# A change to a kernel

A Trainium2 kernel in raw Bass. Each change is traced through the code before it is run; then its result is given, and at the end why.

## The inputs

From the reference program:

~~~python
D_MODEL = 1024
BATCH = 1
SEQ = 256
DEPTH = 2
DEC_BATCH = 8
DEC_SEQ = 8
PAST_LEN = 256
PAGE_SIZE = 128
N_RET_LAYERS = DEPTH // 2
N_MOBA_LAYERS = DEPTH - N_RET_LAYERS
RET_HEADS = 4
RET_DK = D_MODEL // RET_HEADS
RET_DV = 2 * RET_DK
RET_VW = RET_HEADS * RET_DV
RET_CHUNK = 128
ROPE_BASE = 10000.0
MOBA_HEADS = 8
MOBA_HD = D_MODEL // MOBA_HEADS
MOBA_W = MOBA_HEADS * MOBA_HD
MOBA_BLOCK = 256
MOBA_TOPK = 3
MOBA_Q_BLOCK = 64
REL_BUCKETS = 32
REL_MAX_DIST = 128
EPS = 1e-6
kernel_name = "yoco_retention_moba_step"
_drawn_inputs = setup_inputs
def setup_inputs(seed: int = 0) -> dict:
    key = jax.random.key(seed)
    ks = jax.random.split(key, 20)
    n_pages = PAST_LEN // PAGE_SIZE
    n_used = DEC_BATCH * n_pages
    n_phys = n_used + n_used // 4
    def nrm(k, shape, scale):
        return jax.random.normal(k, shape, jnp.float32) * scale
    def gain(k, shape):
        return 1.0 + 0.02 * jax.random.normal(k, shape, jnp.float32)
    ret_in_w = 2 * RET_HEADS * RET_DK + 2 * RET_VW
    return {
        "x_prompt": nrm(ks[0], (BATCH, SEQ, D_MODEL), 1.0),
        "x_sample": nrm(ks[1], (DEC_BATCH, DEC_SEQ, D_MODEL), 1.0),
        "state_ret": nrm(ks[2], (N_RET_LAYERS, DEC_BATCH, RET_HEADS, RET_DK, RET_DV), RET_DK ** -0.5),
        "cache_k": nrm(ks[3], (n_phys, PAGE_SIZE, MOBA_HEADS, MOBA_HD), 1.0),
        "cache_v": nrm(ks[4], (n_phys, PAGE_SIZE, MOBA_HEADS, MOBA_HD), 1.0),
        "page_table": jax.random.permutation(ks[5], n_phys)[:n_used].reshape(DEC_BATCH, n_pages).astype(jnp.int32),
        "ret_norm_w": gain(ks[6], (N_RET_LAYERS, D_MODEL)),
        "ret_w_in": nrm(ks[7], (N_RET_LAYERS, D_MODEL, ret_in_w), D_MODEL ** -0.5),
        "ret_gn_w": gain(ks[8], (N_RET_LAYERS, RET_HEADS, RET_DV)),
        "ret_w_out": nrm(ks[9], (N_RET_LAYERS, RET_VW, D_MODEL), RET_VW ** -0.5),
        "kv_norm_w": gain(ks[10], (D_MODEL,)),
        "w_kv": nrm(ks[11], (D_MODEL, 2 * MOBA_W), D_MODEL ** -0.5),
        "k_norm_w": gain(ks[12], (MOBA_HD,)),
        "moba_norm_w": gain(ks[13], (N_MOBA_LAYERS, D_MODEL)),
        "moba_w_in": nrm(ks[14], (N_MOBA_LAYERS, D_MODEL, 2 * MOBA_W), D_MODEL ** -0.5),
        "q_norm_w": gain(ks[15], (N_MOBA_LAYERS, MOBA_HD)),
        "moba_w_out": nrm(ks[16], (N_MOBA_LAYERS, MOBA_W, D_MODEL), MOBA_W ** -0.5),
        "rel_bias": nrm(ks[17], (REL_BUCKETS, MOBA_HEADS), 0.5),
    }
def setup_inputs(seed=0):
    import zlib
    import numpy as np
    out = dict(_drawn_inputs(seed))
    spreads = {}
    factors = {'ret_gn_w': 5.472,
     'kv_norm_w': 2.907,
     'k_norm_w': 3.073,
     'moba_norm_w': 8.0,
     'q_norm_w': 8.0}
    for name, (base, spread) in spreads.items():
        noise = np.random.default_rng([zlib.crc32(name.encode()), seed]).standard_normal(out[name].shape)
        drawn = base * np.exp(spread * noise) if base else spread * noise
        out[name] = __import__('jax').numpy.asarray(drawn.astype(out[name].dtype))
    for name, factor in factors.items():
        out[name] = (out[name] * factor).astype(out[name].dtype)
    return out
~~~

## The kernel

This version passes the check below. Parts that the changes do not touch are left out, as marked.

~~~python
import math
from contextlib import ExitStack
import numpy as np
import concourse.bass as bass
from concourse import mybir
F32 = mybir.dt.float32
F32R = mybir.dt.float32r
I32 = mybir.dt.int32
ALU = mybir.AluOpType
ACT = mybir.ActivationFunctionType
AX = mybir.AxisListType
P = 128
D = 1024
KT = D // P
TP, TS = 256, 64
T = TP + TS
NSEQ, NEW = 8, 8
RH, DK, DV = 4, 256, 512
MH, HD = 8, 128
PAST, PAGE = 256, 128
NPG = PAST // PAGE
EPS = 1e-6
MASKED = -1e30
# ... lines 24 to 27 left out
NCP = 4
FAR = PAST + NEW - 1
LINE = 392
TOK = [(0, P), (P, P), (TP, TS)]
# ... lines 32 to 36 left out
C_KDP = C_QD + RH * TS
# ... lines 38 to 42 left out
def shape_constants():
# ... lines 44 to 48 left out
    scale = DK ** -0.5
# ... lines 50 to 55 left out
    same = (t[:, None] // NEW == t[None, :] // NEW) & (t[None, :] >= t[:, None])
# ... lines 57 to 59 left out
    for tile in range(2):
        tok = tile * P + np.arange(P)
        c[:, C_KDP + tile * RH:C_KDP + (tile + 1) * RH] = np.exp((TP - 1 - tok)[:, None] * lg[None, :]) * scale
    c[:TS, C_KDS:C_KDS + RH] = np.exp((NEW - 1 - t % NEW)[:, None] * lg[None, :]) * scale
# ... lines 64 to 70 stand in the diff
    big = exact + (np.log(n / np.float32(exact)) / np.float32(math.log(MAX_DIST / exact))
                   * np.float32(BUCKETS - exact)).astype(np.int32)
# ... lines 73 to 75 left out
def make_schedule():
    chunks, steps, use, used = [], [], {}, [0] * 8
    def fill(bank, *key):
        use[(*key, bank)] = used[bank]
        used[bank] += 1
    tiles = [0]
    def chunk(kind, a, b, gaps):
        c = len(chunks)
        chunks.append((kind, a, b))
        steps.append(("CHUNK", c))
        for i in range(TILES[kind]):
            j = tiles[0]
            tiles[0] += 1
            fill(j % 3, "TILE", c, i)
            steps.append(("TILE", c, i, j % 3))
            for s in gaps[i] if i < len(gaps) else []:
                add(*s)
# ... lines 93 to 99 stand in the diff
        for b in banks[s[0]]:
# ... lines 101 to 106 stand in the diff
    for kt in range(KT):
        fill(kt, "X", kt)
# ... lines 109 to 126 left out
    for n, at in enumerate((0, 1, 2, 3, 4, 5, 6, 7)):
        g[at] += u[n]
    for n, step in enumerate(([("FX", 3), ("GNA", 3), ("SG", 3)], [("SS", 3)], [("SR", 3)], [("SM", 3)], [("SH", 3)])):
# ... lines 130 to 144 left out
    for kt in range(KT + 1):
        g[1 + (kt + 1) // 2].append(("NB", kt))
# ... lines 147 to 176 stand in the diff
    return chunks, steps, use
def build(nc, a):
    chunks, steps, use = make_schedule()
    nchunks = len(chunks)
    ctx = ExitStack()
    with ctx:
        def sb(name, shape, dt=F32, stack=ctx):
            return stack.enter_context(nc.sbuf_tensor(name, shape, dt))
        def sem(name):
            return ctx.enter_context(nc.semaphore(name))
# ... lines 187 to 190 left out
        xn_hi = sb("xn_hi", [P, KT, T + TS], F32R)
        xn_lo = sb("xn_lo", [P, KT, T], F32R)
# ... lines 193 to 200 stand in the diff
        rms = sb("rms", [P, 4])
        half = sb("half", [TS, 256])
        knw = sb("knw", [P, HD])
        pages = sb("pages", [1, NSEQ * NPG], I32)
        W_RET, W_KV, W_MOBA, W_GN, W_Q = 0, 8, 16, 24, 40
# ... lines 206 to 239 left out
        def mb(name, shape, dt=F32):
            return sb(name, shape, dt, moba)
        cache = mb("cache", [P, NCP, D])
# ... lines 243 to 271 stand in the diff
        k_rows = nc.dram_tensor("k_rows", (NSEQ, 4, NEW, DK), F32, kind="Internal").ap()
        one_line = nc.dram_tensor("bias_line", (MH, LINE), F32, kind="Internal").ap()
        scratch = nc.dram_tensor("bias_lines", (P, MH, LINE), F32, kind="Internal").ap()
        x_loaded = [sem(f"x_loaded{t}") for t in range(3)]
        const_loaded, cst_loaded = sem("const_loaded"), sem("cst_loaded")
# ... lines 277 to 280 left out
        bank_read = [sem(f"bank_read{i}") for i in range(8)]
# ... lines 282 to 284 left out
        x_hi_done, x_lo_done = sem("x_hi_done"), sem("x_lo_done")
# ... lines 286 to 292 left out
        gated_done = sem("gated_done")
        y_done, y_hi_done, y_lo_done = sem("y_done"), sem("y_hi_done"), sem("y_lo_done")
        fin_stored = sem("fin_stored")
        st_loaded = [sem(f"st_loaded{i}") for i in range(NST)]
        st_stored = [sem(f"st_stored{i}") for i in range(NST)]
# ... lines 298 to 304 stand in the diff
        pv_done = sem("pv_done")
        kss_done = sem("kss_done")
        rows_stored = [sem("rows_stored0"), sem("rows_stored1")]
        sa_max, sa_exp, sa_done = sem("sa_max"), sem("sa_exp"), sem("sa_done")
        a_max, a_exp, a_done = sem("a_max"), sem("a_exp"), sem("a_done")
# ... lines 310 to 313 left out
        class Steps:
# ... lines 315 to 319 left out
            def wait(self):
                self.eng.wait_ge(self.s, self.n)
        def await_free(pe, b, *key):
            if use[(*key, b)]:
                pe.wait_ge(bank_read[b], use[(*key, b)])
        def await_full(eng, b, *key):
            eng.wait_ge(bank_full[b], use[(*key, b)] + 1)
        def await_read(eng, b, *key):
            eng.wait_ge(bank_read[b], use[(*key, b)] + 1)
# ... lines 329 to 338 stand in the diff
            eng.wait_ge(fin_stored, 16 * RH)
            eng.wait_ge(y_lo_done, RH)
# ... lines 341 to 351 left out
        def chunk_source(c):
            kind, h, i = chunks[c]
            if kind[0] == "r" and kind != "ro":
                col = {"rq": h * DK, "rk": RH * DK + h * DK, "rv": 2 * RH * DK + h * DV + i * 256,
# ... lines 356 to 373 left out
        k_out, v_out, y_out = out_rows("k"), out_rows("v"), out_rows("y")
        block = ctx.enter_context(nc.Block())
# ... lines 376 to 381 stand in the diff
            def load_chunk(c):
                if c >= nchunks:
# ... lines 384 to 408 left out
            def load_page(n):
                m, vals = n % 16, n >= 16
                if n >= 16 + NCP:
                    sp.wait_ge(pv_done, n - 15 - NCP)
                elif n >= NCP:
                    await_full(sp, 4, "KP", n - NCP)
                page = sp.value_load(pages[0:1, m:m + 1], min_val=0, max_val=a["cache_k"].shape[0] - 1)
                src = a["cache_v"] if vals else a["cache_k"]
                sp.dma_start(cache[:, n % NCP, :], src[bass.ds(page, 1)].rearrange("o p h d -> p (o h d)"))\
                    .then_inc(cache_loaded[n % NCP], 16)
# ... lines 419 to 433 left out
            for step in steps:
# ... lines 435 to 488 left out
                elif kind == "UP":
                    pair = 4 * step[1] + step[2]
# ... lines 491 to 502 left out
                elif kind == "ME" and 1 <= step[1] <= NCP:
                    if step[1] == 1:
# ... lines 505 to 530 stand in the diff
                        await_read(sp, *tile_use("mk", 3 * c + t))
                    for t, (c0, m) in enumerate(TOK):
# ... lines 533 to 550 stand in the diff
                        await_read(sp, *tile_use("mo", 3 * c + t))
                        sp.dma_start(y_out[t][:, 256 * c:256 * c + 256], rows[0:m, c % 2, t, :])\
# ... lines 553 to 558 left out
            sp.wait_ge(stored, n_stored[0])
        @block.tensor
# ... lines 561 to 577 stand in the diff
                tiles = [(i, b)]
                if c == 0:
                    if i == 1:
                        return
                    tiles = [(0, b), (1, tile_use("rq", 1)[0])]
                    await_free(pe, *tile_use("rq", 1))
# ... lines 584 to 589 left out
                    x_hi, x_lo = ym_hi, ym_lo
                if kind == "ro":
# ... lines 592 to 598 stand in the diff
                for k in range(nk):
                    if i == 0 and k == nk // 2:
                        pe.wait_ge(w_lo_done, 2 * c + 2)
                    if stacked:
                        for n, w in enumerate((hi, lo)):
                            mm = pe.matmul(bank[b][:, 0:256], xn_hi[:, k, TP:T + TS], w[:, k, :],
                                           start=k == 0 and n == 0, stop=k == nk - 1 and n == 1)
# ... lines 606 to 611 stand in the diff
                            c0, m = TOK[i]
                            mm = pe.matmul(bank[b][0:m, 0:256], x[:, k, c0:c0 + m], w[:, k, :], **flags)
                            continue
                        for tile, out in tiles:
# ... lines 616 to 624 stand in the diff
                        mm = pe.matmul(bank[b][0:m, P * k:P * k + P], xT[:, 2 * h + k, c0:c0 + m], ident,
# ... lines 626 to 628 left out
            for step in steps:
# ... lines 630 to 747 left out
                elif kind == "QS":
                    h = step[1]
                    pe.wait_ge(q_done, h + 1)
                    if h == 0:
                        await_free(pe, 7, "QSS")
# ... lines 753 to 755 left out
                    if h < MH - 1:
# ... lines 757 to 764 stand in the diff
                    n = step[1]
                    pe.wait_ge(cache_loaded[n % NCP], 16 * (n // NCP + 1))
# ... lines 767 to 773 left out
                elif kind == "KS":
                    n = step[1]
# ... lines 776 to 788 stand in the diff
                elif kind == "KX":
                    c = step[1]
                    for t in range(3):
                        await_read(pe, *tile_use("mk", 3 * c + t))
                    for i in range(2):
                        await_free(pe, 6 + i, *step)
                        for t, (c0, m) in enumerate(TOK):
# ... lines 796 to 817 stand in the diff
                    await_free(pe, 6, *step)
# ... lines 819 to 832 stand in the diff
                        await_read(pe, 6, "KX", 3)
                        await_read(pe, 7, "KX", 3)
                    await_free(pe, 3, *step)
# ... lines 836 to 852 left out
        def _(act):
# ... lines 854 to 871 left out
            for step in steps:
# ... lines 873 to 909 left out
                elif kind == "ST":
                    n = step[1]
                    act.wait_ge(x_lo_done, (8, 24, 24 + MH + 1)[n])
                    if n:
                        await_full(act, *tile_use(*(("rv", 23), ("mv", 11))[n - 1]))
                    act.activation(xn_hi[:, :, T:T + TS], xn_lo[:, :, TP:T].bitcast(F32), ACT.Copy).then_inc(stack_done, 1)
                elif kind == "ME":
                    head = step[1]
                    await_read(act, *tile_use("mq", head))
# ... lines 919 to 925 stand in the diff
                    done(act.activation(rms[:, 3:4], eps[:, 0:1], ACT.Sqrt))
# ... lines 927 to 986 left out
                            await_read(act, *tile_use("mk", nk - 2))
# ... lines 988 to 1053 left out
                elif kind == "QR":
                    await_full(act, 7, "QSS")
                    act.activation(rsq[:, :], bank[7][:, 0:20], ACT.Sqrt, bias=eps[:, 1:2]).then_inc(bank_read[7], 1)
                elif kind == "KP":
                    n = step[1]
                    await_full(act, 4, *step)
# ... lines 1060 to 1069 stand in the diff
                elif kind == "SA":
                    p = step[1]
                    act.wait_ge(sa_max, p + 1)
                    act.activation(ps[:, p % 2, :], ps[:, p % 2, :], ACT.Exp, bias=nmxs[:, p:p + 1],
                                   accum_out=dens[:, p:p + 1]).then_inc(sa_exp, 1)
# ... lines 1075 to 1082 stand in the diff
                    for n, cols in enumerate((slice(0, TP), slice(TP, TP + P))):
                        ins = act.activation(pp[:, h % 2, cols], pp[:, h % 2, cols], ACT.Exp, bias=nmx[:, h % 2, n:n + 1],
                                             accum_out=den[:, h % 2, n:n + 1])
                    ins.then_inc(a_exp, 1)
                elif kind == "B":
# ... lines 1088 to 1091 left out
                    act.activation(pt[:, h % 2, :], bank[4][:, 0:TP + P], ACT.Copy).then_inc(bank_read[4], 1)
                elif kind == "C":
                    h = step[1]
                    await_read(act, 6, *step)
                    if h == 0:
# ... lines 1097 to 1103 stand in the diff
        def _(dve):
            done = Steps(dve, dve_steps)
# ... lines 1106 to 1117 left out
            def upper_half(dst, b):
                n_half[0] += 1
                dve.wait_ge(half_done, n_half[0])
                return dve.tensor_tensor(dst, bank[b][0:TS, 0:256], half[:, :], ALU.add)
            nk = 0
            for step in steps:
# ... lines 1124 to 1173 left out
                    b = tile_use("mq", head)[0]
                    await_full(dve, *tile_use("mq", head))
# ... lines 1176 to 1178 left out
                elif kind == "TILE":
                    c, i, b = step[1:]
                    what, h, part = chunks[c]
                    if what == "ro":
# ... lines 1183 to 1186 left out
                        dve.tensor_tensor(xT[:, n, :], xT[:, n, :], bank[b][:, 0:T], ALU.add).then_inc(bank_read[b], 1)
                    elif what == "rv" and i == 2:
                        if h:
                            await_full(dve, 5, "OSI", h - 1)
# ... lines 1191 to 1197 stand in the diff
                    elif what == "mk":
                        m = TOK[i][1]
# ... lines 1200 to 1209 left out
                        for d in range(2):
                            ins = dve.scalar_tensor_tensor(rows[0:m, h % 2, i, P * d:P * d + P], src[0:m, P * d:P * d + P],
# ... lines 1212 to 1287 left out
                    dve.tensor_copy(ktc[:, n % 2, 0:4, :], bank[3][:, :].rearrange("p (h k) -> p h k", h=4))\
                        .then_inc(bank_read[3], 1)
# ... lines 1290 to 1310 stand in the diff
                    done.wait()
                    dve.tensor_scalar(ps[:, p % 2, :], ps[:, p % 2, :], dens[:, p:p + 1], None, ALU.mult).then_inc(sa_done, 1)
# ... lines 1313 to 1318 stand in the diff
                                             ALU.mult, ALU.add)
                    dve.scalar_tensor_tensor(pp[:, h % 2, TP:TP + P], bank[3][:, TP:TP + P], rsq[:, 2 * h:2 * h + 1],
                                             tb[:, h, P:TP], ALU.mult, ALU.add).then_inc(bank_read[3], 1)
# ... lines 1322 to 1330 left out
                elif kind == "C":
                    h = step[1]
# ... lines 1333 to 1347 stand in the diff
        def _(pool):
            done = Steps(pool, pool_steps)
# ... lines 1350 to 1354 left out
            for step in steps:
# ... lines 1356 to 1380 left out
                elif kind == "TILE" and chunks[step[1]][0] == "rv" and step[2] == 2:
                    h, part = chunks[step[1]][1:]
                    cols = slice(256 * part, 256 * part + 256)
# ... lines 1384 to 1386 left out
                elif kind == "KT":
# ... lines 1388 to 1392 left out
                    for d in range(2):
                        ins = pool.tensor_tensor(qz_at(d), qT[:, d, TP:T].rearrange("p (g j t) -> p g j t", g=2, j=4), dec,
                                                 ALU.mult)
# ... lines 1396 to 1402 stand in the diff
         ("k_sample", (NSEQ, NEW, MH, HD)), ("v_sample", (NSEQ, NEW, MH, HD))]
def kernel(**inputs):
# ... lines 1405 to 1418 left out
~~~

## The check

Each version is built for the chip and then run in the instruction-level simulator with its race detector on. The run must end, and the outputs must be finite and agree with the reference within bounds. A version can fail by a data race, a semaphore race, a deadlock, NaN or inf, wrong values, a read of memory that it has not written, or a refusal by the build. The simulator fills memory that was never written with NaN and refuses most reads of bytes that still belong to an earlier tile. The race detector takes semaphore waits and drains, with what follows from them, as order. Queue order serves between TensorE's matmuls and transposes, except in the row-tile case below; on another engine it does not order a compute instruction's write after an earlier compute instruction's read, whatever the distance. It also counts as data races, when nothing orders them, two engines on one PSUM bank and 32-partition quadrant, reads included; two matmuls from different row tiles of one tiling mode into one bank and quadrant; and two Pool instructions in which different Q7 cores both read or both write the same 16 partitions, the cores being counted from each operand's start partition. A wait on an engine's compute instruction covers its earlier compute instructions. Most reads of SBUF or PSUM bytes last written under another tensor's name are refused, padding included.

## Change 1, to the kernel above

~~~diff
--- before.py
+++ after.py
@@ -64,7 +64,8 @@
     quad, rest = np.arange(P) // 32, np.arange(P) % 32
     token = np.where(rest < 2 * NEW, 32 * (rest // NEW) + NEW * quad + rest % NEW, -1)
     c[:, C_SEL:C_SB] = token[:, None] == np.arange(TS)[None, :]
-    eye = np.concatenate([np.eye(P), np.ones((P, P))], axis=1)
+    own = np.arange(P)[:, None] % 32 // NEW == np.arange(4)[None, :]
+    eye = np.concatenate([np.eye(P), np.ones((P, P)), np.where(own, 0, MASKED)], axis=1)
     dist = FAR - np.arange(FAR + 1)
     exact = BUCKETS // 2
     n = np.maximum(dist, 1).astype(np.float32)
@@ -93,7 +94,7 @@
         steps.append(("ENDCHUNK", c))
     banks = {"KT": (3, 4), "SC": (5,), "OP": (6, 7), "SF": (3, 4), "OSI": (5,), "FX": (5,), "XC": (), "UP": (6, 7, 3, 4), "SS": (5,), "SR": (), "SG": (), "SM": (),
              "GNA": (), "SH": (), "BT": (6,), "NORM": (7,), "QS": (), "QSS": (7,), "QR": (), "KP": (3, 4), "KS": (),
-             "KX": (6, 7), "SN": (6,), "MB": (), "SA": (5,), "SB": (6,), "OSM": (7,), "PG": (),
+             "KX": (6, 7), "SN": (4,), "MB": (), "SE": (), "SA": (), "SB": (6,), "PV": (), "YT": (5,), "PG": (),
              "A": (3,), "B": (4,), "C": (6,), "W": (), "SQ": (), "NS": (), "RMS": (), "ME": (), "NB": (),
              "ST": (), "PN": ()}
     def add(*s):
@@ -101,6 +102,10 @@
             fill(b, *s)
         if s[0] == "XC" and s[2] == 0:
             fill(5, "UR", s[1])
+        if s[0] == "KS" and s[1] % 8 == 0:
+            fill(5, "PS", s[1] // 8)
+        if s == ("PV", 0):
+            fill(7, "OSM")
         steps.append(s)
     def states(h):
         return [[("XC", h, 0)], [("UP", h, 0)], [("UP", h, 1)], [], [], [("XC", h, 1)], [("UP", h, 2)], [("UP", h, 3)]]
@@ -147,30 +152,24 @@
     g[6].append(("ST", 1))
     for c in range(4):
         chunk("mq", c, 0, g[2 * c:2 * c + 2])
-    kp = []
-    for n in range(NSEQ * NPG):
-        lag = [("KS", n - 1)] if n else []
-        kp.append([("KP", n)] + lag)
-        if n % 4 == 0:
-            fill(5, "PS", n // 4)
-    kp.append([("KS", 15)])
-    kp[0] += [("QS", 6)]
-    kp[1] += [("QS", 7), ("QR",)]
+    kp = [[("QS", 6), ("QS", 7), ("QR",), ("KP", 0)], [("KP", 1), ("KS", 0)], [("KP", 2), ("KS", 1), ("KP", 3)],
+          [("KS", 2), ("KP", 4), ("KS", 3)], [("KP", 5), ("KS", 4)], [("KP", 6), ("KS", 5), ("KP", 7)],
+          [("KS", 6), ("KP", 8), ("KS", 7), ("SE",)], [("KP", 9), ("KS", 8)], [("KP", 10), ("KS", 9), ("KP", 11)],
+          [("KS", 10), ("KP", 12), ("KS", 11)], [("KP", 13), ("KS", 12)], [("KP", 14), ("KS", 13), ("KP", 15)]]
     for c in range(4):
         g = kp[3 * c:3 * c + 3]
         chunk("mk", c, 0, [g[0] + ([("KX", c - 1)] if c else []), g[1], g[2]])
-    chunk("mv", 0, 0, [kp[12] + [("KX", 3)], kp[13], kp[14]])
-    chunk("mv", 1, 0, [kp[15], kp[16] + [("SN",)], [("SA", 0)]])
-    chunk("mv", 2, 0, [[("SA", 1), ("SB", 0)], [("SA", 2), ("SB", 1)], [("SA", 3), ("SB", 2)]])
-    chunk("mv", 3, 0, [[("SB", 3), ("A", 0)], [("A", 1), ("B", 0)], [("A", 2), ("B", 1), ("PN",)]])
-    fill(7, "OSM")
+    chunk("mv", 0, 0, [[("KS", 14), ("KS", 15), ("KX", 3)], [("SN",), ("SA", 0)], [("SA", 1), ("SB", 0)]])
+    chunk("mv", 1, 0, [[("SB", 1), ("SA", 2)], [("PV", 0), ("SA", 3)], [("PV", 1), ("PV", 2)]])
+    chunk("mv", 2, 0, [[("PV", 3)], [("PV", 4)], [("PV", 5)]])
+    chunk("mv", 3, 0, [[("PV", 6), ("A", 0)], [("PV", 7), ("A", 1), ("B", 0)], [("SB", 2), ("A", 2), ("B", 1)]])
+    late = [[("SB", 3)], [("PV", 8), ("PV", 9)], [("PV", 10), ("PV", 11)], [("PV", 12), ("PV", 13)], [("PV", 14), ("PV", 15)],
+            [("PN",)], [("YT",)], [("PG",), ("ST", 2)]]
     for c in range(4):
         g = []
         for i in (2 * c, 2 * c + 1):
-            s = ([("A", i + 3)] if i + 3 < MH else []) + ([("B", i + 2)] if i + 2 < MH else []) + [("C", i)]
-            if i == 7:
-                s += [("PG",), ("ST", 2)]
-            g.append(s)
+            x = ([("A", i + 3)] if i + 3 < MH else []) + ([("B", i + 2)] if i + 2 < MH else []) + [("C", i)]
+            g.append(x + late[i] if i == 7 else late[i] + x)
         chunk("mg", c, 0, g)
     for c in range(4):
         chunk("mo", c, 0, [])
@@ -193,8 +192,8 @@
         ym_hi = sb("ym_hi", [P, KT, T], F32R)
         ym_lo = sb("ym_lo", [P, KT, T], F32R)
         scr = sb("scr", [P, KT, T])
-        eye = sb("eye", [P, 2 * P])
-        ident, ones = eye[:, 0:P], eye[:, P:2 * P]
+        eye = sb("eye", [P, 2 * P + 4])
+        ident, ones, own = eye[:, 0:P], eye[:, P:2 * P], eye[:, 2 * P:2 * P + 4]
         wcols = sb("wcols", [P, 48])
         eps = sb("eps", [P, 2])
         rsb = sb("rsb", [P, T])
@@ -243,29 +242,28 @@
         mkT = mb("mkT", [P, MH, T])
         mqT = mb("mqT", [P, MH, T])
         mvp = mb("mvp", [P, 2, D])
-        mvs = mb("mvs", [TS, D])
+        mvs = mb("mvs", [P, D])
         rows = mb("rows", [P, 2, 3, 256])
         ktc = mb("ktc", [P, 2, MH, P])
         tb = mb("tb", [P, MH, TP])
-        bs = mb("bs", [P, PAST])
+        bs = mb("bs", [P, 2, PAST + NEW])
         bn = mb("bn", [P, 4, TS])
-        sst = mb("sst", [P, 4, 2 * P])
-        sstn = mb("sstn", [TS, 4 * P])
         ps = mb("ps", [P, 2, T])
-        pts, ptn = sst, sstn.ap().rearrange("j (s k) -> j s k", s=4)
-        free = ktc.ap().rearrange("p s h k -> p s (h k)")[:, :, 0:2 * (TP + P)]
-        pp = free[:, 0, :].rearrange("p (s k) -> p s k", s=2)
-        pt = free[:, 1, :].rearrange("p (s k) -> p s k", s=2)
-        sqs = mb("sqs", [P, NSEQ, MH, NEW])
-        sqp = mb("sqp", [P, 2, TP])
-        yf, yfs = sqp, sqs.ap().rearrange("p b h t -> p (b h t)").rearrange("p (h i) -> p h i", h=MH)
-        junk = mb("junk", [P, P])
-        rsq = mb("rsq", [P, 20])
-        kss = mb("kss", [P, 2, 2])
-        nmx = mb("nmx", [P, 2, 2])
-        den = mb("den", [P, 2, 2])
-        nmxs = mb("nmxs", [P, 4])
-        dens = mb("dens", [P, 4])
+        ptn = mb("ptn", [P, 4, P])
+        wide = mb("wide", [P, 16, P])
+        spread = wide.ap().rearrange("p n (b x) -> p n b x", x=32)[:, :, :, 0:NEW]
+        flat_ktc = ktc.ap().rearrange("p s h k -> p s (h k)")
+        pp = flat_ktc[:, 0, 0:2 * (TP + P)].rearrange("p (s k) -> p s k", s=2)
+        pt = flat_ktc[:, 1, 0:2 * (TP + P)].rearrange("p (s k) -> p s k", s=2)
+        yf = flat_ktc[:, :, 2 * (TP + P):D]
+        sqs = flat_ktc[:, 1, 0:4 * P].rearrange("p (g h m) -> p g h m", g=2, m=32)
+        sqp = flat_ktc[:, 1, 4 * P:D].rearrange("p (s t) -> p s t", s=2)
+        ops = ps.ap().rearrange("p s t -> p (s t)")[:, 0:4 * P]
+        yfs = wide.ap().rearrange("p n k -> p (n k)")[:, 0:4 * P].rearrange("p (h i) -> p h i", h=MH)
+        junk = scr[:, 0, 0:P]
+        small = mb("small", [P, 40])
+        rsq, nmxs, dens = small[:, 0:20], small[:, 20:24], small[:, 24:28]
+        kss, nmx, den = (small[:, at:at + 4].rearrange("p (a b) -> p a b", a=2) for at in (28, 32, 36))
         moba.close()
         bank = [ctx.enter_context(nc.psum_tensor(f"bank{i}", [P, 512], F32)) for i in range(8)]
         v_rows = nc.dram_tensor("v_rows", (NSEQ, 4, NEW, DV), F32, kind="Internal").ap()
@@ -298,7 +296,8 @@
         act_steps, dve_steps, pool_steps = sem("act_steps"), sem("dve_steps"), sem("pool_steps")
         table_loaded, knw_loaded, pages_loaded = sem("table_loaded"), sem("knw_loaded"), sem("pages_loaded")
         line_stored, lines_stored = sem("line_stored"), sem("lines_stored")
-        bias_loaded, bn_masked = sem("bias_loaded"), sem("bn_masked")
+        bias_loaded, tb_loaded, bn_done = sem("bias_loaded"), sem("tb_loaded"), sem("bn_done")
+        wide_cleared, pads_cleared = sem("wide_cleared"), sem("pads_cleared")
         qs_done = sem("qs_done")
         cache_loaded = [sem(f"cache_loaded{i}") for i in range(NCP)]
         ks_done = sem("ks_done")
@@ -329,10 +328,15 @@
         def await_ks(eng, n):
             if n < 0:
                 return
-            if n % 4 == 3:
-                await_full(eng, 5, "PS", n // 4)
+            if n % 8 == 7:
+                await_full(eng, 5, "PS", n // 8)
             else:
-                eng.wait_ge(ks_done, n + 1 - (n + 1) // 4)
+                eng.wait_ge(ks_done, n + 1 - (n + 1) // 8)
+        def window(n, bb):
+            return wide[:, n, 24 * bb:24 * bb + 32]
+        parts = [s for s in steps if s[0] in ("C", "PG")]
+        def y_part(*step):
+            return 3 * KT + parts.index(step) + 1
         def await_ret_over(eng):
             for s in range(RH * NSEQ - NST, RH * NSEQ):
                 eng.wait_ge(st_stored[s % NST], 16 * (s // NST + 1))
@@ -376,6 +380,7 @@
         @block.sync
         def _(sp):
             n_stored = [0]
+            skew = MH * LINE - 1
             def store(dst, src):
                 sp.dma_start(dst, src).then_inc(stored, 16)
                 n_stored[0] += 16
@@ -505,26 +510,20 @@
                         sp.wait_ge(pages_loaded, 16)
                         await_ret_over(sp)
                     load_page(step[1] - 1)
+                elif kind == "ME" and step[1] == 5:
+                    sp.wait_ge(lines_stored, 64)
+                    for h in range(MH):
+                        r0 = 32 * (h % 4)
+                        sp.dma_start(bs[r0:r0 + 32, h // 4, :],
+                                     bass.AP(scratch.tensor, h * LINE + FAR - PAST, [[0, 4], [skew, NEW], [1, PAST + NEW]]))\
+                            .then_inc(bias_loaded, 16)
                 elif kind == "KP":
                     n = step[1]
-                    if 1 <= n <= 12:
+                    if n:
                         load_page(n + 3)
-                    lines, skew = scratch.tensor, MH * LINE - 1
-                    if n == 5:
-                        sp.wait_ge(lines_stored, 64)
-                        for b2 in range(2):
-                            sp.dma_start(bs[TS * b2:TS * b2 + TS, :],
-                                         bass.AP(lines, FAR - PAST, [[LINE, MH], [skew, NEW], [1, PAST]])).then_inc(bias_loaded, 16)
-                    if n in (6, 7, 8, 9):
-                        if n == 6:
-                            sp.wait_ge(bn_masked, 1)
-                        pair = n - 6
-                        for b2 in range(2):
-                            c0 = (2 * pair + b2) * NEW
-                            sp.dma_start(bn[TS * b2:TS * b2 + TS, pair, c0:c0 + NEW],
-                                         bass.AP(lines, FAR, [[LINE, MH], [skew, NEW], [1, NEW]])).then_inc(bias_loaded, 16)
                     if n == 10:
-                        sp.dma_start(tb[:, :, :], bass.AP(lines, FAR - P, [[skew, P], [LINE, MH], [1, TP]])).then_inc(bias_loaded, 16)
+                        sp.dma_start(tb[:, :, :], bass.AP(scratch.tensor, FAR - P, [[skew, P], [LINE, MH], [1, TP]]))\
+                            .then_inc(tb_loaded, 16)
                 elif kind == "KX":
                     c = step[1]
                     for t in range(3):
@@ -533,18 +532,14 @@
                         sp.dma_start(k_out[t][:, 256 * c:256 * c + 256], rows[0:m, c % 2, t, :])\
                             .then_inc(rows_stored[c % 2], 16)
                 elif kind == "SN":
-                    for n in range(16, 20):
-                        load_page(n)
-                elif kind == "TILE" and chunks[step[1]][0] == "mg":
-                    g = 2 * chunks[step[1]][1] + step[2]
-                    if g < 6:
-                        load_page(20 + 2 * g)
-                        load_page(21 + 2 * g)
+                    load_page(16 + NCP - 1)
+                elif kind == "PV" and 1 <= step[1] <= 16 - NCP:
+                    load_page(15 + NCP + step[1])
                 elif kind == "A" and step[1] == 3:
                     for t in range(3):
                         await_read(sp, *tile_use("mv", 9 + t))
                     for t, (c0, m) in enumerate(TOK):
-                        store(v_out[t], mvp[:, t, :] if t < 2 else mvs[:, :])
+                        store(v_out[t], mvp[:, t, :] if t < 2 else mvs[0:TS, :])
                 elif kind == "ENDCHUNK" and chunks[step[1]][0] == "mo":
                     c = chunks[step[1]][1]
                     for t, (c0, m) in enumerate(TOK):
@@ -561,17 +556,6 @@
         def _(pe):
             def close(mm, b):
                 mm.then_inc(bank_full[b], 1)
-            def page_values(n, h):
-                b, pg = n // 2, n % 2
-                if h == 0:
-                    pe.wait_ge(cache_loaded[n % NCP], 16 * ((16 + n) // NCP + 1))
-                col = P * pg + TS * (b % 2) + NEW * h
-                mm = pe.matmul(bank[7][:, TS * h + NEW * b:TS * h + NEW * b + NEW], cache[:, n % NCP, P * h:P * h + P],
-                               pts[:, b // 2, col:col + NEW], start=False, stop=n == 15 and h == MH - 1, skip_group_check=True)
-                if n == 15 and h == MH - 1:
-                    close(mm, 7)
-                elif h == MH - 1:
-                    mm.then_inc(pv_done, 1)
             def project(step):
                 _, c, i, b = step
                 kind, h, part = chunks[c]
@@ -592,7 +576,7 @@
                     x_hi, x_lo, k0, nk = ym_hi, ym_lo, 4 * (h % 2), 4
                     if i == 0 and part == 0:
                         pe.wait_ge(y_lo_done, h + 1)
-                first = {"rq": 8, "mq": 16, "mk": 24, "mo": 32}.get(kind) if h == 0 and i == 0 and part == 0 else None
+                first = {"rq": 8, "mq": 16, "mk": 24}.get(kind) if h == 0 and i == 0 and part == 0 else None
                 stacked = kind in ("rv", "mk", "mv", "mo") and i == 2
                 if stacked and h == 0 and part == 0:
                     pe.wait_ge(stack_done, {"rv": 1, "mk": 2, "mv": 2, "mo": 3}[kind])
@@ -606,6 +590,8 @@
                         continue
                     if first:
                         pe.wait_ge(x_lo_done, first - 8 + k + 1)
+                    if kind == "mo" and h == 0 and i == 0:
+                        pe.wait_ge(x_lo_done, y_part("C", k))
                     for n, (w, x) in enumerate(((hi, x_hi), (hi, x_lo), (lo, x_hi))):
                         flags = {"start": k == 0 and n == 0, "stop": k == nk - 1 and n == 2 and kind != "mo"}
                         if kind in ("rv", "mk", "mv", "mo"):
@@ -616,9 +602,6 @@
                             mm = pe.matmul(bank[out][:, 0:T], w[:, k, P * tile:P * tile + P], x[:, k0 + k, :], **flags)
                             if flags["stop"]:
                                 close(mm, out)
-                    if kind == "mg":
-                        for n in range(2):
-                            page_values(2 * (2 * h + i) + k // 4, 2 * (k % 4) + n)
                 if kind == "mo":
                     c0, m = TOK[i]
                     for k in range(2):
@@ -757,8 +740,7 @@
                         mm.then_inc(qs_done, 1)
                     else:
                         for pair in range(4):
-                            mm = pe.matmul(bank[7][:, 16 + pair:17 + pair],
-                                           sqs[:, 2 * pair:2 * pair + 2].rearrange("p b h t -> p (b h t)"), ones[:, 0:1],
+                            mm = pe.matmul(bank[7][:, 16 + pair:17 + pair], flat_ktc[:, 1, P * pair:P * pair + P], ones[:, 0:1],
                                            start=True, stop=True)
                         close(mm, 7)
                 elif kind == "KP":
@@ -776,13 +758,16 @@
                     b, pg = n // 2, n % 2
                     await_read(pe, 3, "KP", n)
                     await_read(pe, 4, "KP", n)
-                    if n % 4 == 0:
-                        await_free(pe, 5, "PS", n // 4)
-                    for h in range(MH):
-                        col = P * pg + TS * (b % 2) + NEW * h
-                        mm = pe.matmul(bank[5][:, col:col + NEW], ktc[:, n % 2, h, :], mqT[:, h, TP + NEW * b:TP + NEW * b + NEW],
-                                       start=True, stop=True)
-                    if n % 4 == 3:
+                    if n % 8 == 0:
+                        await_free(pe, 5, "PS", n // 8)
+                    for half_at in range(2):
+                        cols = slice(PAST * half_at + P * pg, PAST * half_at + P * pg + P)
+                        for j in range(4):
+                            h = 4 * half_at + j
+                            mm = pe.matmul(bank[5][32 * j:32 * j + 32, cols], window(2 * h + b // 4, b % 4), ktc[:, n % 2, h, :],
+                                           start=n % 8 == 0 and half_at == 0, stop=n % 8 == 7 and half_at == 1,
+                                           skip_group_check=True)
+                    if n % 8 == 7:
                         close(mm, 5)
                     else:
                         mm.then_inc(ks_done, 1)
@@ -796,22 +781,15 @@
                             mm = pe.transpose(bank[6 + i][:, c0:c0 + m], rows[0:m, c % 2, t, P * i:P * i + P], ident[0:m, 0:m])
                         close(mm, 6 + i)
                 elif kind == "SN":
-                    await_free(pe, 6, *step)
+                    await_free(pe, 4, *step)
                     await_read(pe, 6, "KX", 3)
                     await_read(pe, 7, "KX", 3)
-                    o = bank[6][0:TS, :].rearrange("p (b h t) -> p b h t", b=NSEQ, h=MH)
-                    for h in range(MH):
-                        mm = pe.matmul(o[:, :, h, :], mkT[:, h, TP:T], mqT[:, h, TP:T], start=True, stop=True)
-                    close(mm, 6)
-                elif kind == "SA":
-                    pair = step[1]
-                    if pair == 0:
-                        await_read(pe, 5, "PS", 3)
-                        await_read(pe, 6, "SN")
-                    await_free(pe, 5, *step)
-                    for pg in range(2):
-                        pe.transpose(bank[5][:, P * pg:P * pg + P], sst[:, pair, P * pg:P * pg + P], ident)
-                    close(pe.transpose(bank[5][:, PAST:PAST + TS], sstn[:, P * pair:P * pair + P], ident[0:TS, 0:TS]), 5)
+                    for u in range(4):
+                        for j in range(4):
+                            h, c0 = 4 * (u % 2) + j, TP + 32 * (u // 2)
+                            mm = pe.matmul(bank[4][32 * j:32 * j + 32, TS * u:TS * u + TS], mqT[:, h, c0:c0 + 32], mkT[:, h, TP:T],
+                                           start=True, stop=True)
+                    close(mm, 4)
                 elif kind == "SB":
                     pair = step[1]
                     pe.wait_ge(sa_done, pair + 1)
@@ -819,14 +797,38 @@
                     for pg in range(2):
                         pe.transpose(bank[6][:, P * pg:P * pg + P], ps[:, pair % 2, P * pg:P * pg + P], ident)
                     close(pe.transpose(bank[6][0:TS, PAST:PAST + P], ps[:, pair % 2, PAST:T], ident), 6)
+                elif kind == "PV":
+                    m = step[1]
+                    b, pg = m // 2, m % 2
+                    if m == 0:
+                        await_free(pe, 7, "OSM")
+                    if m % 8 == 0:
+                        await_read(pe, 6, "SB", 2 * (m // 8) + 1)
+                    pe.wait_ge(cache_loaded[(16 + m) % NCP], 16 * ((16 + m) // NCP + 1))
+                    for half_at in range(2):
+                        u = 2 * (b // 4) + half_at
+                        for j in range(4):
+                            h = 4 * half_at + j
+                            mm = pe.matmul(bank[7][32 * j:32 * j + 32, P * u:P * u + P], window(8 * half_at + 4 * pg + j, b % 4),
+                                           cache[:, (16 + m) % NCP, P * h:P * h + P], start=m == 0 and half_at == 0, stop=False,
+                                           skip_group_check=True)
+                    mm.then_inc(pv_done, 1)
                 elif kind == "PN":
-                    await_free(pe, 7, "OSM")
+                    pe.wait_ge(pads_cleared, 1)
                     await_read(pe, 6, "SB", 3)
                     await_read(pe, *tile_use("mv", 11))
-                    new = ptn.rearrange("j s (c h t) -> j (s c) h t", c=2, t=NEW)
-                    for h in range(MH):
-                        pe.matmul(bank[7][:, TS * h:TS * h + TS], mvs[:, P * h:P * h + P], new[:, :, h, :],
-                                  start=h == 0, stop=False, skip_group_check=True)
+                    for u in range(4):
+                        for j in range(4):
+                            h = 4 * (u % 2) + j
+                            mm = pe.matmul(bank[7][32 * j:32 * j + 32, P * u:P * u + P], ptn[:, u, 32 * j:32 * j + 32],
+                                           mvs[:, P * h:P * h + P], start=False, stop=u == 3, skip_group_check=True)
+                    close(mm, 7)
+                elif kind == "YT":
+                    await_free(pe, 5, *step)
+                    await_read(pe, 7, "OSM")
+                    for u in range(4):
+                        mm = pe.transpose(bank[5][:, P * u:P * u + P], ops[:, P * u:P * u + P], ident)
+                    close(mm, 5)
                 elif kind == "A":
                     h = step[1]
                     if h == 0:
@@ -919,7 +921,12 @@
                     if head >= 2:
                         act.wait_ge(qs_done, head - 1)
                     act.activation(sqp[:, head % 2, :], ps[:, head % 2, 0:TP], ACT.Square)
-                    act.activation(sqs[:, :, head, :], ps[:, head % 2, TP:T].rearrange("p (b t) -> p b t", t=NEW), ACT.Square)
+                    act.activation(sqs[:, :, head, :], ps[:, head % 2, TP:T].rearrange("p (g m) -> p g m", g=2), ACT.Square)
+                    if head == 0:
+                        act.wait_ge(wide_cleared, 1)
+                    act.activation(spread[:, 2 * head:2 * head + 2, :, :],
+                                   ps[:, head % 2, TP:T].rearrange("p (g b t) -> p g b t", g=2, t=NEW), ACT.Copy,
+                                   scale=wcols[:, W_Q:W_Q + 1])
                     act.activation(mqT[:, head, :], ps[:, head % 2, :], ACT.Copy, scale=wcols[:, W_Q:W_Q + 1])\
                         .then_inc(q_done, 1)
                 elif kind == "X":
@@ -1060,10 +1067,6 @@
                     await_ks(act, n - 2)
                     act.activation(ktc[:, n % 2, 4:8, :], bank[4][:, :].rearrange("p (h k) -> p h k", h=4), ACT.Copy)\
                         .then_inc(bank_read[4], 1)
-                elif kind == "KS" and step[1] % 4 == 3:
-                    pair = step[1] // 4
-                    await_full(act, 5, "PS", pair)
-                    act.activation(sst[:, pair, :], bank[5][:, 0:2 * P], ACT.Copy).then_inc(bank_read[5], 1)
                 elif kind == "KX":
                     await_full(act, 7, *step)
                     act.activation(mkT[:, 2 * step[1] + 1, :], bank[7][:, 0:T], ACT.Copy).then_inc(bank_read[7], 1)
@@ -1075,8 +1078,16 @@
                 elif kind == "SB":
                     p = step[1]
                     await_full(act, 6, *step)
-                    act.activation(pts[:, p, :], bank[6][:, 0:PAST], ACT.Copy)
-                    act.activation(ptn[:, p, :], bank[6][0:TS, PAST:PAST + P], ACT.Copy).then_inc(bank_read[6], 1)
+                    if p == 0:
+                        act.wait_ge(pads_cleared, 1)
+                    if p == 2:
+                        act.wait_ge(pv_done, 8)
+                    act.activation(spread[:, 8 * (p % 2):8 * (p % 2) + 8, :, :],
+                                   bank[6][:, 0:PAST].rearrange("p (n b t) -> p n b t", b=4, t=NEW), ACT.Copy)
+                    act.activation(ptn[0:TS, p, :], bank[6][0:TS, PAST:PAST + P], ACT.Copy).then_inc(bank_read[6], 1)
+                elif kind == "YT":
+                    await_full(act, 7, "OSM")
+                    act.activation(ops, bank[7][:, :], ACT.Copy).then_inc(bank_read[7], 1)
                 elif kind == "A":
                     h = step[1]
                     act.wait_ge(a_max, h + 1)
@@ -1097,7 +1108,7 @@
                         await_full(act, *tile_use("mv", 11))
                     act.activation(xn_hi[:, h, 0:TP], yf[:, h % 2, :], ACT.Copy).then_inc(x_hi_done, 1)
                 elif kind == "PG":
-                    await_read(act, 7, "OSM")
+                    await_read(act, 5, "YT")
                     await_full(act, *tile_use("mv", 11))
                     act.activation(xn_hi[:, :, TP:T], yfs[:, :, :], ACT.Copy).then_inc(x_hi_done, 1)
         @block.vector
@@ -1191,7 +1202,7 @@
                             dve.wait_ge(vs_lo_done, 2 * h)
                         upper_half(vs[:, 256 * part:256 * part + 256], b).then_inc(bank_read[b], 1)
                     elif what == "mv" and i == 2:
-                        upper_half(mvs[:, 256 * h:256 * h + 256], b).then_inc(bank_read[b], 1)
+                        upper_half(mvs[0:TS, 256 * h:256 * h + 256], b).then_inc(bank_read[b], 1)
                     elif what == "mg":
                         await_full(dve, b, *step[:3])
                         dve.tensor_tensor(scr[:, 2 * h + i, :], bank[b][:, 0:T], rsb[:, :], ALU.mult).then_inc(bank_read[b], 1)
@@ -1290,21 +1301,36 @@
                 elif kind == "KX":
                     await_full(dve, 6, *step)
                     dve.tensor_copy(mkT[:, 2 * step[1], :], bank[6][:, 0:T]).then_inc(bank_read[6], 1)
-                elif kind == "SN":
-                    await_full(dve, 6, *step)
-                    dve.tensor_copy(sstn[:, :], bank[6][0:TS, :]).then_inc(bank_read[6], 1)
+                elif kind == "SE":
+                    await_full(dve, 5, "PS", 0)
+                    dve.wait_ge(bias_loaded, 16 * MH)
+                    for u in range(2):
+                        ins = dve.scalar_tensor_tensor(ps[:, u, 0:PAST], bank[5][:, PAST * u:PAST * u + PAST],
+                                                       rsq[:, 16 + u:17 + u], bs[:, u, 0:PAST], ALU.mult, ALU.add)
+                    ins.then_inc(bank_read[5], 1)
                 elif kind == "SA":
                     p = step[1]
+                    r = rsq[:, 16 + p:17 + p]
                     if p == 0:
-                        dve.wait_ge(bias_loaded, 16 * 11)
-                    await_full(dve, 5, *step)
+                        dve.wait_ge(bn_done, 1)
+                        await_full(dve, 4, "SN")
                     if p >= 2:
                         await_full(dve, 6, "SB", p - 2)
-                    r = rsq[:, 16 + p:17 + p]
-                    dve.scalar_tensor_tensor(ps[:, p % 2, 0:PAST], bank[5][:, 0:PAST], r, bs[:, :], ALU.mult, ALU.add)
-                    dve.scalar_tensor_tensor(ps[:, p % 2, PAST:T], bank[5][:, PAST:T], r, bn[:, p, :], ALU.mult, ALU.add)\
-                        .then_inc(bank_read[5], 1)
-                    await_read(dve, 5, *step)
+                        await_full(dve, 5, "PS", 1)
+                        at = PAST * (p - 2)
+                        ins = dve.scalar_tensor_tensor(ps[:, p % 2, 0:PAST], bank[5][:, at:at + PAST], r, bs[:, p % 2, 0:PAST],
+                                                       ALU.mult, ALU.add)
+                        if p == 3:
+                            ins.then_inc(bank_read[5], 1)
+                    ins = dve.scalar_tensor_tensor(ps[:, p % 2, PAST:T], bank[4][:, TS * p:TS * p + TS], r, bn[:, p, :],
+                                                   ALU.mult, ALU.add)
+                    if p == 3:
+                        ins.then_inc(bank_read[4], 1)
+                        await_read(dve, 4, "SN")
+                        await_read(dve, 5, "PS", 1)
+                    else:
+                        done(ins)
+                        done.wait()
                     dve.tensor_reduce(nmxs[:, p:p + 1], ps[:, p % 2, :], AX.X, ALU.max, negate=True).then_inc(sa_max, 1)
                     dve.wait_ge(sa_exp, p + 1)
                     done(dve.reciprocal(dens[:, p:p + 1], dens[:, p:p + 1]))
@@ -1313,6 +1339,8 @@
                 elif kind == "A":
                     h = step[1]
                     await_full(dve, 3, *step)
+                    if h == 0:
+                        dve.wait_ge(tb_loaded, 16)
                     if h >= 2:
                         await_full(dve, 4, "B", h - 2)
                     dve.scalar_tensor_tensor(pp[:, h % 2, 0:TP], bank[3][:, 0:TP], rsq[:, 2 * h + 1:2 * h + 2], tb[:, h, :],
@@ -1333,15 +1361,17 @@
                     await_full(dve, 6, *step)
                     dve.wait_ge(gate_done, h + 1)
                     dve.tensor_tensor(yf[:, h % 2, :], bank[6][:, 0:TP], scr[:, h, 0:TP], ALU.mult).then_inc(bank_read[6], 1)
-                    dve.wait_ge(x_hi_done, 24 + h + 1)
+                    dve.wait_ge(x_hi_done, y_part("C", h))
                     dve.tensor_tensor(xn_lo[:, h, 0:TP], yf[:, h % 2, :], xn_hi[:, h, 0:TP].bitcast(F32), ALU.subtract)\
                         .then_inc(x_lo_done, 1)
                 elif kind == "PG":
-                    await_full(dve, 7, "OSM")
+                    await_full(dve, 5, "YT")
                     dve.wait_ge(gate_done, MH)
-                    dve.tensor_tensor(yfs[:, :, :], bank[7][:, :].rearrange("p (h i) -> p h i", h=MH), scr[:, :, TP:T],
-                                      ALU.mult).then_inc(bank_read[7], 1)
-                    dve.wait_ge(x_hi_done, 24 + MH + 1)
+                    dve.tensor_tensor(yfs.rearrange("p h (g m) -> p h g m", g=2),
+                                      bank[5][:, :].rearrange("p (g h m) -> p h g m", g=2, h=MH),
+                                      scr[:, :, TP:T].rearrange("p h (g m) -> p h g m", g=2),
+                                      ALU.mult).then_inc(bank_read[5], 1)
+                    dve.wait_ge(x_hi_done, y_part("PG"))
                     dve.tensor_tensor(xn_lo[:, :, TP:T], yfs[:, :, :], xn_hi[:, :, TP:T].bitcast(F32), ALU.subtract)\
                         .then_inc(x_lo_done, 1)
         @block.gpsimd
@@ -1396,7 +1426,23 @@
                     ins.then_inc(qz_done, 1)
                 elif kind == "MB":
                     await_ret_over(pool)
-                    pool.memset(bn[:, :, :], MASKED).then_inc(bn_masked, 1)
+                    pool.memset(wide[:, :, :], 0.0).then_inc(wide_cleared, 1)
+                    pool.wait_ge(wide_cleared, 1)
+                    pool.memset(mvs[TS:P, :], 0.0)
+                    pool.memset(ptn[TS:P, :, :], 0.0).then_inc(pads_cleared, 1)
+                    pool.wait_ge(pads_cleared, 1)
+                    done(pool.memset(bn[:, :, :], MASKED))
+                elif kind == "ME" and step[1] == MH - 1:
+                    pool.wait_ge(bias_loaded, 16 * MH)
+                    pool.wait_ge(const_loaded, 16 * 6)
+                    done.wait()
+                    for u in range(4):
+                        at = TS // 2 * (u // 2)
+                        ins = pool.tensor_tensor(bn[:, u, at:at + TS // 2].rearrange("p (b t) -> p b t", b=4),
+                                                 bs[:, u % 2, PAST:PAST + NEW].rearrange("p (o t) -> p o t", o=1)
+                                                 .broadcast_to((P, 4, NEW)),
+                                                 own.rearrange("p (b o) -> p b o", o=1).broadcast_to((P, 4, NEW)), ALU.add)
+                    ins.then_inc(bn_done, 1)
 _OUTS = [("y_prompt", (1, TP, D)), ("y_sample", (NSEQ, NEW, D)),
          ("ret_state_prompt", (1, 1, RH, DK, DV)), ("ret_state_sample", (1, NSEQ, RH, DK, DV)),
          ("k_prompt", (1, TP, MH, HD)), ("v_prompt", (1, TP, MH, HD)),
~~~

### Trace

1. Hunks in order.
 - `eye` gains four `own` columns.
 - `banks`: SN moves to bank 4, YT takes 5. SE, PV and YT are new. PS fills at KS 0 and 8, OSM at PV 0.
 - The schedule of KP, KS, SA, SB, PV, late steps is rewritten.
 - Buffers: `mvs` has 128 rows, `bs` [P,2,264], and `wide`, `ptn`, `small` are new. `sqs`, `sqp`, `yf` lie in `ktc`, `ops` in `ps`, `yfs` in `wide`, `junk` in `scr`.
 - Semaphores: `tb_loaded`, `bn_done`, `wide_cleared`, `pads_cleared`; `await_ks` counts by 8.
 - SP: the `bs` loads move to ME 5; value page loads now come at KP, SN and PV.
 - PE: KS, SN, PV, PN, YT. ACT: ME, SB, YT. DVE: SE, SA, PG. Pool: MB, ME 7.

2. Does `window(n, bb)` select one sequence? `spread` writes columns 32b to 32b+7; the window is 24bb to 24bb+31. For bb=0, block 0 lands at offset 0. For bb=1 the window is 24..55 and block 1, at 32, lands at 8. For bb=3 it is 72..103 and block 3, at 96, lands at 24. No second block enters. Row 32j+8bb+t therefore holds head j of the half, and the other rows receive zeros from the Pool memset.

3. KS accumulation in bank 5. At n=0, half 0, `start` is set for each j, in quadrant j. Half 1 (columns 256..383) and n=1 (128..255) find clear bits and overwrite; n=2 adds. The Trainium skill's PSUM page states that clearing is per bank and quadrant, so the four starts do not disturb each other. The n=8 start follows `await_free(pe, 5, "PS", 1)`, which needs SE's increment. For `await_ks`, n=8 gives 9-1=8: seven increments from 0..6 plus n=8. n=15 uses bank_full.

4. Can SE and KS deadlock? The list is KS 6, KP 8, KS 7, SE, then KP 9, KS 8. DVE reaches SE after its KP 8 copy; KS 7 needs only KP 7 reads. KP 8's copy waits for KS 6. Besides its page, KP 3 before KS 2 needs only bank reads of KP 2 and KS 1. No cycle.

5. Aliases in `ktc`. `sqs` (slot 1, 0..511) and `sqp` (512..1023) are read by QS and QSS. KP 1 is the first writer of slot 1; its copies wait for a PE result issued after QSS. `pp`, `pt`, `yf` occupy 0..767 and 768..1023, after KS 15. The tensor name stays `ktc`. An earlier retention buffer's outstanding DMA under slot 1 at ME 0 would matter, but its allocation is left out, so nothing printed shows one.

6. Norm indices. `flat_ktc[:,1,128*pair:...]` is g=pair//2, heads 4(pair%2)+j, m, so rows are 32j+m, equal to the score rows. `rsq[:,16+p]` matches SN's u and SE's u. SE reads `rsq` after PS 0, whose chain passes through DVE's later ktc copies, so DVE's earlier work is covered.

7. Bias. The DMA puts head h at partitions 32(h%4), half h//4; the source repeats four times over 8 rows of 264. Row t starts at 7-t and ends by 270, inside LINE 392. Column 256 is FAR-t, as the old `bn` load had. Pool adds `own`, 0 where p%32//8 equals b, to columns 32(u//2)+8b+t. Pool waits for bias 128, const 96 and its own memset by `done.wait()`. Where MB, the six constant loads and the `lines_stored` stores stand is left out.

8. Pool cores. `wide` memset covers 128 partitions, then `mvs[TS:P]` starts at 64, where different cores would write the same partitions. `pool.wait_ge(wide_cleared, 1)` closes it; `pads_cleared` separates the next full memset.

9. SA. For p=0,1, SE wrote columns 0..255; SA adds 256..319, and `done.wait()` covers both writes. For p=2,3 the PS 1 columns 0..255 and 256..511 are used after SB p-2 is full. At p=3 bank_read of 5 and 4 increments once each, matching fills PS 1 and SN. B 0 comes after SA 3. Closed.

10. SB and PV. SB p writes `spread[:, 8(p%2):+8]`, n=4pg+j; PV reads `8*half_at+4*pg+j`. SB 2 overwrites n=0..7 while PV 0..7 read them? `act.wait_ge(pv_done, 8)` orders it, and PV 7 precedes SB 2 in the list. PV 0 waits SB 1, PV 8 waits SB 3. KS readers of `wide` precede SB on PE, and ACT waits for SB's bank.

11. Pages. KP 1..15 load 4..18, SN loads 19, PV 1..12 load 20..31. Page 20 waits pv_done 1, the reader of page 16; page 31 waits 12. PV 15 waits 16*(31//4+1)=128 on slot 3, after eight loads. Closed.

12. PN and YT. `ptn` rows 0..63 come from ACT, 64..127 from Pool; `mvs` likewise from DVE and Pool. PE waits `pads_cleared`, SB 3 and mv 11. Thus no unwritten rows enter the K=128 product. PV's only starts are at m=0, u=0; u=1..3 begin on clear bits. ACT copies bank 7 to `ops` after all `ps` transposes; YT turns rows into columns 256g+32h+m, which PG rearranges correctly. Does PG's write to `wide` race PV? YT follows PN and PV on PE, so bank_full[5] orders it.

13. The y counts. Only i=7 puts `late` after C, so C 0..7 give 25..32 and PG 33; ST 2 waits 24+8+1=33. `mo` waits 25+k for k=0..7, the old numbers.

14. `junk` in `scr[:,0,0:128]`: mg's DVE write follows PE work behind the KS and mk reads; the `junk` statements themselves are left out. Space: `moba` goes from about 87.2 KB to 87776 bytes, small growth; the total cannot be formed.

15. Weighing: no printed access lacks an order, and shapes, counts and masks agree. The riskiest new access is SB 2 overwriting `wide` under PV, closed by `act.wait_ge(pv_done, 8)`. The residual risk is the unseen retention layout under slot 1 of `ktc`, and the place of MB. The forecast is a pass.

Verdict before the run: it passes the check (chance of passing: 73 in 100).

### Result

The version passed the check. It also gave the right result on a Trainium2 chip.

## Why change 1 passed

A near version failed with a data race:

~~~text
RaceCondition: Serialization hazard (Pool instruction with Q7 core 4 writing SBUF partitions 64-79 then Pool instruction with Q7 core 0 writing SBUF partitions 64-79): the earlier instruction is Pool instruction #77 and engine Pool is only synchronized with Pool instructions through #76 when the current instruction issues; two Q7 cores both reading, or both writing, the same 16 SBUF partitions at the same time can corrupt data and hang the Pool engine (seen on trn2 hardware). Make the Pool engine wait for the earlier instruction's completion before it issues the current one.
Earlier instruction:
[cut]
~~~

From that version to this one:

~~~diff
--- before.py
+++ after.py
@@ -165,5 +165,5 @@
     chunk("mv", 3, 0, [[("PV", 6), ("A", 0)], [("PV", 7), ("A", 1), ("B", 0)], [("SB", 2), ("A", 2), ("B", 1)]])
     late = [[("SB", 3)], [("PV", 8), ("PV", 9)], [("PV", 10), ("PV", 11)], [("PV", 12), ("PV", 13)], [("PV", 14), ("PV", 15)],
-            [("PN",)], [("YT",), ("PG",)], [("ST", 2)]]
+            [("PN",)], [("YT",)], [("PG",), ("ST", 2)]]
     for c in range(4):
         g = []
@@ -1428,6 +1428,8 @@
                     await_ret_over(pool)
                     pool.memset(wide[:, :, :], 0.0).then_inc(wide_cleared, 1)
+                    pool.wait_ge(wide_cleared, 1)
                     pool.memset(mvs[TS:P, :], 0.0)
                     pool.memset(ptn[TS:P, :, :], 0.0).then_inc(pads_cleared, 1)
+                    pool.wait_ge(pads_cleared, 1)
                     done(pool.memset(bn[:, :, :], MASKED))
                 elif kind == "ME" and step[1] == MH - 1:
~~~

The change could most easily have broken in Pool's `MB` branch, where memsets starting at partition 0 alternate with memsets starting at 64. By the settled rule, the cores are counted from each operand's start partition. Core 4 of `pool.memset(wide[:, :, :], 0.0)` therefore writes partitions 64-79, and core 0 of `pool.memset(mvs[TS:P, :], 0.0)` writes the same ones. The GPSIMD page says consecutive Pool instructions are no barrier between the cores.

The near version lacked `pool.wait_ge(wide_cleared, 1)` and `pool.wait_ge(pads_cleared, 1)`. Its message names "Q7 core 4 writing SBUF partitions 64-79 then" core 0 on the same partitions, with Pool synchronized only through #76 where the earlier instruction is #77. That order of cores fits `wide` then `mvs`, likely the reported pair. From `ptn`, which starts at 64, to `bn`, which starts at 0, the cores would come in the order 0 then 4, so the second wait guards the reverse case. The first wait closes the reported pair. The second covers the `ptn` memset and the `mvs` memset before it. Each wait removed alone was not run. The near version also placed `PG` elsewhere in the schedule; the message does not concern that.

The trace in hindsight. The forecast was right. Step 8 decided it: it found that a memset starting at 64 sets different cores on the same partitions as the full memset, and it named both waits that close it. Recounted and in agreement are the `await_ks` value 8 at n=8, the y counts 25 to 33, slot 3's wait of 128, and the `moba` total of 87776 bytes against 87200 before. Step 15 ranked SB 2 over `wide` as riskiest, while the near run failed at step 8's place. Steps 5, 7 and 14 rested partly on left-out lines: the retention layout under `ktc`, the place of `MB`, and the `junk` statements. The pass settles those doubts for the checker, and the chip run gave the right result.

To carry over. When a change adds Pool memsets back to back, compare the start partition of each operand with its neighbour's, even where the tensors differ. If the starts differ and the partitions overlap, look for a drain or a wait by Pool that covers the earlier instruction, on its own increment or on that of a later Pool compute instruction.
